# A change to a kernel

A Trainium2 kernel in raw Bass. Each change is traced through the code before it is run; then its result is given, and at the end why.

## The inputs

From the reference program:

~~~python
D_MODEL = 2048
BATCH = 1
SEQ = 256
DEPTH = 1
DEC_BATCH = 8
DEC_SEQ = 8
PAST_LEN = 2048
PAGE_SIZE = 128
E_A = D_MODEL // 2
HA = 4
DA = E_A // HA
CHUNK = 128
HB = 4
E_B = D_MODEL // 2
DV = E_B // HB
DK = DV // 2
K_B = HB * DK
GATE_RANK = 16
GATE_TAU = 16.0
GLA_CHUNK = 16
PLE_DIM = 256
EPS = 1e-6
SPLIT_SIZES = (E_A, E_A, E_A, K_B, K_B, E_B, E_B, GATE_RANK, D_MODEL, D_MODEL)
N_IN = sum(SPLIT_SIZES)
kernel_name = "hybrid_gmlp_gla_gated_merge_step"
_drawn_inputs = setup_inputs
def setup_inputs(seed: int = 0) -> dict:
    key = jax.random.key(seed)
    ks = jax.random.split(key, 20)
    f32 = jnp.float32
    nrm = lambda k, shape, scale: jax.random.normal(k, shape, f32) * scale
    return {
        "x_prompt": nrm(ks[0], (BATCH, SEQ, D_MODEL), 1.0),
        "x_sample": nrm(ks[1], (DEC_BATCH, DEC_SEQ, D_MODEL), 1.0),
        "p_prompt": nrm(ks[2], (DEPTH, BATCH, SEQ, PLE_DIM), 1.0),
        "p_sample": nrm(ks[3], (DEPTH, DEC_BATCH, DEC_SEQ, PLE_DIM), 1.0),
        "state_gla": nrm(ks[4], (DEPTH, DEC_BATCH, HB, DK, DV), 0.5),
        "g_pre": 1.0 + nrm(ks[5], (DEPTH, D_MODEL), 0.05),
        "w_in": nrm(ks[6], (DEPTH, D_MODEL, N_IN), D_MODEL ** -0.5),
        "g_v": 1.0 + nrm(ks[7], (DEPTH, E_A), 0.05),
        "w_s": nrm(ks[8], (DEPTH, HA, CHUNK, CHUNK), CHUNK ** -0.5),
        "b_s": 1.0 + nrm(ks[9], (DEPTH, HA, CHUNK), 0.1),
        "w_a2": nrm(ks[10], (DEPTH, GATE_RANK, K_B), GATE_RANK ** -0.5),
        "b_a": nrm(ks[11], (DEPTH, K_B), 0.1),
        "g_o": 1.0 + nrm(ks[12], (DEPTH, HB, DV), 0.05),
        "w_pa": nrm(ks[13], (DEPTH, E_A, D_MODEL), E_A ** -0.5),
        "w_pb": nrm(ks[14], (DEPTH, E_B, D_MODEL), E_B ** -0.5),
        "w_o": nrm(ks[15], (DEPTH, D_MODEL, D_MODEL), D_MODEL ** -0.5),
        "g_post": 1.0 + nrm(ks[16], (DEPTH, D_MODEL), 0.05),
        "w_pg": nrm(ks[17], (DEPTH, D_MODEL, D_MODEL), D_MODEL ** -0.5),
        "w_pe": nrm(ks[18], (DEPTH, PLE_DIM, D_MODEL), PLE_DIM ** -0.5),
    }
def setup_inputs(seed=0):
    import zlib
    import numpy as np
    out = dict(_drawn_inputs(seed))
    spreads = {}
    factors = {}
    for name, (base, spread) in spreads.items():
        noise = np.random.default_rng([zlib.crc32(name.encode()), seed]).standard_normal(out[name].shape)
        drawn = base * np.exp(spread * noise) if base else spread * noise
        out[name] = __import__('jax').numpy.asarray(drawn.astype(out[name].dtype))
    for name, factor in factors.items():
        out[name] = (out[name] * factor).astype(out[name].dtype)
    return out
~~~

## The kernel

This version passes the check below. Parts that the changes do not touch are left out, as marked.

~~~python
from contextlib import ExitStack, contextmanager
import concourse.bass as bass
import numpy as np
from concourse import mybir
F32, F32R, I32 = mybir.dt.float32, mybir.dt.float32r, mybir.dt.int32
ACT = mybir.ActivationFunctionType
ALU = mybir.AluOpType
P = 128
D = 2048
SEQ, CHUNK = 256, 128
DEC_B, DEC_L = 8, 8
DEC = DEC_B * DEC_L
T = SEQ + DEC
EA = EB = D // 2
HA, HB = 4, 4
WAVE = 4
DV, DK = EB // HB, EB // HB // 2
RANK, TAU, EPS = 16, 16.0, 1e-6
PLE = 256
KX = D // P
KE = EA // P
UK = 8
BLK = 32
NBLK = SEQ // BLK
MID = BLK // 2 - 1
GRP = BLK // DEC_L
# ... lines 27 to 30 left out
S_VA = S_ZB + KE
S_ZA = S_VA + KE
# ... lines 33 to 40 left out
C_ID, C_ONE, C_ATT, C_ATS, C_RESET = 0, P, 2 * P, 3 * P, 3 * P + DEC
C_LOWER = C_RESET + T
C_CONSTS = C_LOWER + 1
class Tally:
    def __init__(self, sem, value=0):
        self.sem, self.base, self.k = sem, value, 0
    @property
    def value(self):
        return self.base + self.k
    def up(self, ins):
        ins.then_inc(self.sem, 1)
        self.k += 1
    def next(self, eng, n=1):
        self.k += n
        eng.wait_ge(self.sem, self.value)
# ... lines 56 to 66 left out
def build(nc, A, O):
    ctx = ExitStack()
    with ctx:
        XC = 8
        XB = KX // XC
        def sem(name):
            return ctx.enter_context(nc.semaphore(name))
        KB = 1024
# ... lines 75 to 78 left out
        def at(name, off, shape, dtype=F32):
            assert off + int(np.prod(shape[1:])) * 4 <= total, name
            return nc.alloc_sbuf_tensor_at(name, shape, dtype, offset=start + off)
        W0, XG0, M0, Y0, X0, C0 = 0, 48 * KB, 88 * KB, 128 * KB, 168 * KB, 188 * KB
        TB = T * 4
# ... lines 84 to 94 left out
        slot = HB * TB
# ... lines 96 to 102 left out
        k_256 = at("k_256", M0 + 2 * slot, [P, HB, SEQ])
        k_sb = at("k", M0 + 3 * slot, [P, HB, T])
        q_mid = at("q_mid", M0 + 4 * slot, [P, HB, T])
        k_mid = at("k_mid", M0 + 5 * slot, [P, HB, T])
        q_dec = at("q_dec", M0 + 6 * slot, [P, HB, T])
        wa2 = at("w_a2_sb", M0 + 7 * slot, [P, HB * DK])
        alr = at("a_lr", M0 + 7 * slot + 2 * KB, [P, T])
        alr_hi = at("a_lr_hi", M0 + 6 * slot, [P, T], F32R)
        alr_hl = at("a_lr_hi_and_lo", M0 + 6 * slot + TB, [P, T], F32R)
        wa_hi = at("w_a2_hi", M0 + 4 * slot, [P, HB * DK], F32R)
        wa_lo = at("w_a2_lo", M0 + 4 * slot + 2 * KB, [P, HB * DK], F32R)
        q_64 = at("q_64", M0 + 7 * slot, [P, HB, 2, 64])
        q_128 = at("q_128", M0 + 7 * slot + 2 * KB, [P, HB, P])
        v_parts = at("v_parts", M0 + 4 * slot, [DEC, 2, EB], F32R)
        k_parts = at("k_parts", M0 + 6 * KB, [DEC, 2, HB * DK], F32R)
        k_ts = at("k_tokens_dec", M0 + 3 * slot, [DEC, HB * DK])
        o_sb = at("o", M0 + 2 * slot, [P, KE, T])
        q_x = at("q_among_zeros", M0 + 7 * slot, [P, HB, DEC_B, BLK])
        oq = at("o_old_states", M0 + 5 * slot + 2 * TB, [P, DEC_B // GRP, DV])
        za_gate = at("za_gate", M0, [P, KE, T])
        va_t = at("va_tokens", Y0 + 28 * KB, [P, 2, EA])
        wb = at("w_s_dec_rows", Y0 + 21 * KB, [P, DEC_L + 1, KE, DEC_L])
        sp_part = at("spatial_dec_part", Y0 + 15 * KB, [P, KE, DEC])
        ws_0 = at("w_s_t_0", M0 + 7 * slot, [P, HA, CHUNK])
# ... lines 127 to 134 stand in the diff
        kx_t = at("k_stacked_rows", Y0 + 8 * KB, [P, DEC_B, DK], F32R)
        v_ts = at("v_tokens_dec", Y0 + 12 * KB, [DEC, EB])
        att_s = at("att_dec", Y0 + 16 * KB, [DEC, HB, DEC])
        st = at("state", Y0 + 17 * KB, [P, KE, DK])
        v_t = at("v_tokens", Y0 + 20 * KB, [P, 2, EB])
        v_hi = at("v_tokens_hi", M0 + 12 * KB, [P, KE, 2, P], F32R)
        v_lo = at("v_tokens_lo", Y0 + 20 * KB, [P, 2, EB], F32R)
        ak = at("att_and_kd", Y0 + 28 * KB, [P, 2, HB, SEQ + DK])
        ak_hi_0 = at("att_and_kd_hi_0", M0, [P, HB, SEQ + DK], F32R)
        ak_hi_1 = [at(f"att_and_kd_hi_1{n}", o, [P, HB // 2, P + DK], F32R) for n, o in enumerate((Y0 + 18 * KB, M0 + 28 * KB))]
        AK_PARTS = ((0, 0, HB, ak_hi_0), (1, 0, HB // 2, ak_hi_1[0]), (1, HB // 2, HB, ak_hi_1[1]))
        ak_lo = at("att_and_kd_lo", Y0 + 28 * KB, [P, 2, HB, SEQ + DK], F32R)
        wr_raw = at("w_alr_raw", Y0 + 23 * KB, [P, KX, BLK])
        wr = at("w_alr_scaled", Y0 + 25 * KB, [P, KX, BLK])
# ... lines 149 to 156 stand in the diff
        x_sb = at("x_sb", X0, [P, KX, T])
        v_sb = at("v_b", X0, [P, KE, T])
        va_sb = at("v_a", X0, [P, KE, T])
        sp_sb = at("spatial", X0, [P, KE, T])
        zb_gate = at("zb_gate", X0 + 10 * KB, [P, KE, T])
        mo_sb = at("mo", X0, [P, KX, T])
        off = C0
        small = {}
        for name, shape in (("params", [P, C_PARAMS]), ("consts", [P, C_CONSTS]), ("w_s_t", [P, HA, CHUNK]),
                            ("b_s_sb", [P, HA, CHUNK]), ("decays", [P, HB, 2 * NBLK + 8]),
                            ("r_tok", [P, T]), ("tmp", [P, 4, T]), ("sig", [P, 2, T]), ("warm", [P, 8])):
            if name == "tmp":
                last_parts = at("last_squares_parts", off + 2 * TB, [P, 2, T], F32R)
            small[name] = at(name, off, shape)
            off += -(-int(np.prod(shape[1:])) * 4 // 32) * 32
        ones_r = at("ones_r", off, [P, P], F32R)
        par, con, wst, bs = (small[n] for n in ("params", "consts", "w_s_t", "b_s_sb"))
        decays, r_tok, tmp, sig = (small[n] for n in ("decays", "r_tok", "tmp", "sig"))
        ident, ones = con[:, C_ID:C_ID + P], con[:, C_ONE:C_ONE + P]
# ... lines 176 to 178 left out
            return x[:, :, SEQ:T].rearrange("p h (b t) -> p b h t", t=DEC_L)
        bank = [ctx.enter_context(nc.psum_tensor(f"bank{b}", [P, 512], F32)) for b in range(8)]
        VT_STEPS = {S_V + 5: (0, 4), S_V + 7: (4, 2), S_ZB: (6, 2), S_ZB + 2: (8, 8), S_ZB + 5: (16, 8), S_ZB + 6: (24, 8)}
        KT_STEPS = {S_ZB + 3: (0, 8), S_ZB + 4: (8, 8)}
# ... lines 183 to 189 stand in the diff
        Q_BANKS = (6, 7, 0, 1)
        NORM_BANK = 3
        x_loaded = [sem(f"x_loaded{c}") for c in range(XC)]
        x_first, w_first = sem("x_first_loaded"), sem("w_first_loaded")
# ... lines 194 to 209 left out
        sq_ready, last_squared = sem("sq_ready"), sem("last_squared")
        o_squared = sem("o_squared")
        sum_done = sem("sum_done")
        var_ready = sem("var_ready")
        r_ready = sem("r_ready")
        r_stored, r_spread = sem("r_heads_stored"), sem("r_o_loaded")
# ... lines 216 to 225 left out
        rows_stored, rows_loaded = sem("rows_stored"), sem("rows_loaded")
        op_done, op_copied = sem("o_and_state_done"), sem("o_and_state_copied")
        vp_hi, vp_lo = sem("v_tokens_rounded"), sem("v_tokens_split")
        ak_rounded, ak_split = sem("att_and_kd_rounded"), sem("att_and_kd_split")
# ... lines 230 to 236 stand in the diff
        wb_loaded, sp_dec_ready = sem("w_s_dec_rows_loaded"), sem("sp_dec_ready")
        samples_gated = sem("samples_gated")
        sp_done, sp_read = sem("sp_done"), sem("sp_read")
        s0_loaded = [sem(f"s0_loaded{b}") for b in range(DEC_B)]
        s0_stored = [sem(f"s0_stored{b}") for b in range(DEC_B)]
        st_stored, cv_stored = sem("st_stored"), sem("cv_stored")
# ... lines 243 to 247 left out
        m_full, m_rounded, m_split = sem("m_full"), sem("m_rounded"), sem("m_split")
        p_loaded, p_rounded, p_split = sem("p_loaded"), sem("p_rounded"), sem("p_split")
        xr_loaded = [sem(f"xr_loaded{c}") for c in range(4)]
        pe_read, last_kept, last_done = sem("pe_read"), sem("last_kept"), sem("last_done")
# ... lines 252 to 258 stand in the diff
        @block.sync
        def _(sp):
            def load_x(c):
# ... lines 262 to 268 left out
            for k in (2, 3):
                half = slice(WAVE * (k % 2), WAVE * (k % 2) + WAVE)
                sp.dma_start(x_sb[:, k:k + 1, :], A["x_t"][:, k:k + 1, :]).then_inc(x_third if k == 2 else x_loaded[1], 16)
                sp.dma_start(raw[:, 1, half], A["w_units"][1][:, half]).then_inc(w_third if k == 2 else raw_loaded[1], 16)
# ... lines 273 to 278 left out
            for u in range(4, 8):
                sp.wait_ge(lo_ready, u - 3)
                load_unit(u)
                if u == 5:
                    for dst, name in ((con, "consts"), (wa2, "w_a2_rows"), (wst, "w_s_t"), (bs, "b_s_rows")):
                        sp.dma_start(dst[:], A[name]).then_inc(consts_loaded, 16)
            def store_part(part, twin):
                sp.dma_start(v_rows[:, twin, part], v_parts[:, part, :].bitcast(F32)).then_inc(rows_stored, 16)
                sp.dma_start(k_rows[:, part, twin], k_parts[:, part, :].bitcast(F32)).then_inc(rows_stored, 16)
            def load_rows(h):
                rows = slice(BLK * h, BLK * h + BLK)
# ... lines 290 to 316 left out
        def _(act):
            sig_t, m_full_t, out_t = Tally(sig_done), Tally(m_full), Tally(out_ready)
            def copy_o_and_state(i):
                act.wait_ge(op_done, i + 1)
                act.activation(o_sb[:, i, 0:SEQ], bank[OP_BANKS[i]][:, 0:SEQ], ACT.Copy).then_inc(op_copied, 1)
                act.activation(st[:, i, :], bank[OP_BANKS[i]][:, SEQ:SEQ + DK], ACT.Copy).then_inc(op_copied, 1)
            def split_hi(s, i=None, halves=(0, 1)):
                for half in halves:
# ... lines 325 to 329 left out
                    act.activation(whi[:, q], raw[:, q], ACT.Copy).then_inc(hi_ready, 1)
# ... lines 331 to 333 left out
            act.activation(small["warm"][0:1, 1:2], ak[0:1, 1, 0, P:P + 1], ACT.Copy).then_inc(tables_loaded, 1)
            for c in range(XC):
                for k in (2 * c, 2 * c + 1):
# ... lines 337 to 343 left out
                    if k:
                        act.activation(xhi[:, k, :], x_sb[:, k, :], ACT.Copy, scale=col(C_GPRE, k)).then_inc(x_rounded, 1)
                    if k in (0, 2):
                        act.wait_ge(w_third if c else w_first, 16)
                        act.activation(whi[:, c, 0:WAVE], raw[:, c, 0:WAVE], ACT.Copy).then_inc(hi_half, 1)
                    if k in (1, 3):
                        act.wait_ge(raw_loaded[c], 16)
                        act.activation(whi[:, c, WAVE:UK], raw[:, c, WAVE:UK], ACT.Copy).then_inc(hi_ready, 1)
                if c > 1:
# ... lines 353 to 355 left out
                    act.activation(whi[:, c % 4], raw[:, c % 4], ACT.Copy).then_inc(hi_ready, 1)
                act.activation(squares[:, 2 * c:2 * c + 2, :], x_sb[:, 2 * c:2 * c + 2, :], ACT.Square).then_inc(squared, 1)
            def root(n, out, x):
                act.wait_ge(var_ready, n)
                act.activation(out, x, ACT.Sqrt).then_inc(r_ready, 1)
            for s in range(S_K + 2, S_V):
                split_hi(s)
                if s == S_K + 3:
                    act.wait_ge(consts_loaded, 16 * 4)
                    act.wait_ge(sq_ready, 1)
                    act.activation(wa_hi[:], wa2[:], ACT.Copy).then_inc(wa_rounded, 1)
# ... lines 367 to 372 left out
            for t, s in enumerate(range(S_V, S_ZB)):
                split_hi(s)
                if t == 1:
                    act.wait_ge(spans_ready, 4)
                    act.activation(q_dec[:], cum[:], ACT.Exp, scale=1 / TAU).then_inc(exps_ready, 1)
                    act.activation(k_mid[:], q_mid[:], ACT.Exp, scale=-1 / TAU).then_inc(exps_ready, 1)
                if t == 2:
                    act.wait_ge(exps_ready, 2)
                    act.activation(q_mid[:], q_mid[:], ACT.Exp, scale=1 / TAU).then_inc(exps_ready, 1)
                    act.activation(k_dec[:], k_dec[:], ACT.Exp, scale=1 / TAU).then_inc(exps_ready, 1)
# ... lines 383 to 387 left out
            def finish(b):
                act.wait_ge(st_ready, HB * (b + 1))
# ... lines 390 to 399 left out
            for t, s in enumerate(range(S_ZB, S_VA)):
# ... lines 401 to 405 left out
                if t == 0:
                    act.wait_ge(att_done, 1)
                    act.wait_ge(att_masked, 3)
                    for sub in range(2):
                        r0, r1 = 2 * BLK * sub, 2 * BLK * sub + BLK
                        part = bank[6][:, 0:P].rearrange("p (h t) -> p h t", h=HB)
                        for c in range(2):
                            act.activation(ak[r0:r1, c, :, P * c + r1:P * c + r1 + BLK], part[r0 + BLK * c:r1 + BLK * c],
                                           ACT.Copy).then_inc(att_copied, 1)
                    part = bank[7][:, 0:2 * P].rearrange("p (h t) -> p h t", h=HB)
# ... lines 416 to 420 left out
                if t == 2:
                    act.wait_ge(vts_ready, 2 * (P // BLK))
                    act.activation(v_parts[:, 0, :], v_ts[:], ACT.Copy).then_inc(parts_hi, 1)
                    act.wait_ge(kts_ready, 2 * (P // BLK))
                    act.activation(k_parts[:, 0, :], k_ts[:], ACT.Copy).then_inc(parts_hi, 1)
# ... lines 426 to 437 left out
            for c, s in enumerate(range(S_VA, S_ZA)):
                if c == 0:
# ... lines 440 to 444 left out
                    act.wait_ge(op_copied, 2 * KE)
                    act.dma_start(O["st_prompt"].rearrange("i v d -> v i d"), st[:]).then_inc(st_stored, 16)
                split_hi(s)
                if c == 2:
                    act.wait_ge(st_stored, 16)
                    load_s0(4)
                    act.dma_start(wb[:], A["w_s_dec_rows"]).then_inc(wb_loaded, 16)
                if c == 0:
                    act.wait_ge(q_zeroed, 1)
                    for n in range(GRP):
                        act.activation(q_x[:, :, n::GRP, DEC_L * n:DEC_L * n + DEC_L],
                                       q_dec[:, :, SEQ:T].rearrange("p h (b t) -> p h b t", t=DEC_L)[:, :, n::GRP, :],
                                       ACT.Copy).then_inc(q_ready, 1)
# ... lines 458 to 464 left out
                    load_s0(7)
                if c >= 2:
                    finish(c - 2)
            for b, s in enumerate(range(S_ZA, S_U)):
# ... lines 469 to 505 stand in the diff
            act.wait_ge(cv_stored, 16)
            for j, s in enumerate(range(S_U, S_GATE)):
                split_hi(s)
                act.wait_ge(y_full, j + 1)
                act.activation(yhi[0][:, j, :], tmp[:, 2 + j % 2, :], ACT.Copy).then_inc(y_rounded, 1)
                act.wait_ge(yb_full, j + 1)
                act.activation(yhi[1][:, j, :], o_sb[:, j, :], ACT.Copy, scale=col(C_GO, j)).then_inc(y_rounded, 1)
            with repeat(act, KX // 2, {sig_t: 4, m_full_t: 2}) as i:
                for b in range(2):
                    for g in range(3):
                        n = 3 * b + g
                        for half in range(2):
                            q = 2 * (n % 2) + half
                            turn = 16 * ((S_GATE + n + 2) // 2 + 1)
                            used = 2 * (S_GATE + n + 2) + half - 3
                            act.wait_ge(raw_loaded[q], 48 * i + turn)
                            act.wait_ge(units_used, 12 * i + used)
                            act.activation(whi[:, q], raw[:, q], ACT.Copy).then_inc(hi_ready, 1)
                        if g < 2:
                            act.wait_ge(acc_read, 6 * i + (S_GATE + n + 1))
                            sig_t.up(act.activation(sig[:, g, :], tmp[:, g, :], ACT.Sigmoid))
                        else:
                            m_full_t.next(act)
                            act.activation(mhi[:, 2 * i + b, :], tmp[:, 2, :], ACT.Copy).then_inc(m_rounded, 1)
# ... lines 530 to 536 left out
            act.activation(p_hi[:], p_raw[:], ACT.Copy).then_inc(p_rounded, 1)
# ... lines 538 to 543 left out
            act.activation(tmp[:, 0, :], bank[(S_WO + KX - 1) % 2][:, 0:T], ACT.Square).then_inc(last_squared, 1)
# ... lines 545 to 548 left out
            def round_h(k):
                act.wait_ge(h_full, k + 1)
                act.activation(mhi[:, k, :], h_sb[:, k, :], ACT.Copy).then_inc(h_rounded, 1)
            for n in range(4):
                act.wait_ge(units_used, 2 * S_PE + n + 1)
                for c in range(4 if n < 3 else 3):
                    act.activation(pe_out[:, 4 * n + c, :], bank[PE_BANKS[n][c]][:, 0:T], ACT.Copy).then_inc(pe_read, 1)
                if n == 3:
                    act.activation(last_hi[:], whi[:, 3, UK - PLE // P:UK].bitcast(F32), ACT.Copy).then_inc(last_kept, 1)
# ... lines 558 to 562 left out
                act.activation(whi[:, n], raw[:, n], ACT.Copy).then_inc(hi_ready, 1)
            round_h(6)
            round_h(7)
            for c in range(4, KX // 2):
# ... lines 567 to 569 left out
                act.activation(whi[:, q], raw[:, q], ACT.Copy).then_inc(hi_ready, 1)
# ... lines 571 to 600 left out
        def _(dve):
            own = Tally(dve_own)
# ... lines 603 to 606 left out
            st_t = Tally(st_ready)
            def then(ins):
                own.up(ins)
                dve.wait_ge(dve_own, own.value)
            def low(q, ready, used):
# ... lines 612 to 619 stand in the diff
                dve.wait_ge(units_used, 2 * s + 2 if i is None else by * i + (2 * s + 2))
            def variance(out, src, n):
                then(dve.tensor_scalar(out, src, 1.0 / n, EPS, ALU.mult, ALU.add))
                dve.reciprocal(out, out).then_inc(var_ready, 1)
            dve.wait_ge(par_loaded, 16)
            def add_squares(c):
                dve.wait_ge(squared, c + 1)
                then(dve.tensor_tensor(squares[:, 0:2, :], squares[:, 0:2, :], squares[:, 2 * c:2 * c + 2, :], ALU.add))
# ... lines 628 to 660 left out
            def add_in_parts(parts, total, x, y):
                own.up(dve.tensor_tensor(parts[:, 0, :], x, y, ALU.add))
                then(dve.tensor_tensor(total, x, y, ALU.add))
                return dve.tensor_tensor(parts[:, 1, :], total, parts[:, 0, :].bitcast(F32), ALU.subtract)
            add_in_parts(sq_parts, squares[:, 4, :], squares[:, 0, :], squares[:, 1, :]).then_inc(sq_ready, 1)
            dve.wait_ge(consts_loaded, 16 * 4)
            dve.tensor_copy(ones_r[:], ones).then_inc(ones_set, 1)
# ... lines 668 to 678 left out
            for s in range(S_K + 2, S_V):
# ... lines 680 to 682 left out
                if s == S_K + 3:
                    dve.wait_ge(sum_done, 1)
                    variance(tmp[:, 0, :], bank[5][:, 0:T], D)
                    dve.wait_ge(r_ready, 1)
# ... lines 687 to 689 left out
                    dve.scalar_tensor_tensor(alr_hl[:, :], alr_hi[:, :].bitcast(F32), con[:, C_LOWER:C_LOWER + 1],
                                             alr[:, :], ALU.mult, ALU.add).then_inc(alr_ready, 1)
# ... lines 692 to 700 left out
                if s == S_Q + 2:
# ... lines 702 to 704 left out
                    dve.wait_ge(dve_own, own.value)
                    dve.scalar_tensor_tensor(cum[:], k_dec[:], -1.0, k_dec[:], ALU.mult, ALU.min)\
                       .then_inc(absneg_ready, 1)
                if s == S_Q + 3:
# ... lines 709 to 713 left out
                    dve.wait_ge(dve_own, own.value)
# ... lines 715 to 734 left out
            def gla_inputs(t):
# ... lines 736 to 753 left out
                elif t == 5:
# ... lines 755 to 757 left out
                    dve.wait_ge(dve_own, own.value)
# ... lines 759 to 763 left out
            def k_dec_to_tokens(n):
                ct, pf = n // 4, n % 4
                rows, to = slice(BLK * ct, BLK * ct + BLK), slice(BLK * pf, BLK * pf + BLK)
                dve.transpose(k_ts[rows, :].rearrange("p (h f) -> p h f", f=DK)[:, :, to],
                              k_dec[to, :, SEQ + BLK * ct:SEQ + BLK * ct + BLK]).then_inc(kts_ready, 1)
            def v_dec_to_tokens(n):
                ct, pf = n // 4, n % 4
                rows, to = slice(BLK * ct, BLK * ct + BLK), slice(BLK * pf, BLK * pf + BLK)
                dve.transpose(v_ts[rows, :].rearrange("p (i f) -> p i f", f=P)[:, :, to],
                              v_sb[to, :, SEQ + BLK * ct:SEQ + BLK * ct + BLK]).then_inc(vts_ready, 1)
            def v_to_tokens(n):
                tiles, ct, pf = slice(4 * (n // 16), 4 * (n // 16) + 4), n // 4 % 4, n % 4
                rows, to = slice(BLK * ct, BLK * ct + BLK), slice(BLK * pf, BLK * pf + BLK)
# ... lines 777 to 779 left out
            def some_v_to_tokens(s):
                if s in VT_STEPS:
                    first, n = VT_STEPS[s]
                    dve.wait_ge(acc_read, S_V + 4 if first + n <= 16 else S_V + KE)
                    for m in range(first, first + n):
                        v_to_tokens(m)
            for t, s in enumerate(range(S_V, S_ZB)):
# ... lines 787 to 793 left out
                if t >= 6:
                    dve.wait_ge(dve_own, own.value)
# ... lines 796 to 803 left out
            def k_to_tokens(n):
                ct, pf = n // 4, n % 4
                rows, to = slice(BLK * ct, BLK * ct + BLK), slice(BLK * pf, BLK * pf + BLK)
# ... lines 807 to 809 left out
            for t, s in enumerate(range(S_ZB, S_VA)):
                split_lo(s)
                gate_input(s, t)
                if t == 0:
                    dve.wait_ge(att_zeroed, 3)
                    dve.wait_ge(att_done, 1)
                    for c in range(2):
                        for g in range(4):
                            b0, b1 = BLK * g, BLK * g + BLK
# ... lines 819 to 833 left out
                if s in KT_STEPS:
                    first, n = KT_STEPS[s]
# ... lines 836 to 838 left out
            def new_state(b):
                dve.wait_ge(kv_done, b + 1)
                dve.wait_ge(oq_done, b + 1)
                for h in range(HB):
                    kv = bank[4 + h][:, DV * (b % 2):DV * (b % 2) + DV]
                    st_t.up(dve.scalar_tensor_tensor(s0[b][:, h, :], s0[b][:, h, :],
                                                     decays[:, h, DDEC + b:DDEC + b + 1], kv, ALU.mult, ALU.add))
            def va_to_tokens(n):
                tiles = slice(4 * (n // 16), 4 * (n // 16) + 4)
                pf, ct = n // 4 % 4, n % 4
                rows, to = slice(BLK * pf, BLK * pf + BLK), slice(BLK * ct, BLK * ct + BLK)
                x = va_sb[rows, tiles, 0:SEQ].rearrange("p i (c t) -> p i c t", t=BLK)[:, :, ct::4, :]
                dst = va_t[to, :, :].rearrange("p c (i f) -> p i c f", f=P)
                dve.transpose(dst[:, tiles, :, rows], x).then_inc(vat_ready, 1)
# ... lines 853 to 857 left out
            for c, s in enumerate(range(S_VA, S_ZA)):
                if c >= 2:
                    new_state(c - 2)
                some_to_tokens(c)
                split_lo(s)
                sums(s)
                acc_t.up(dve.tensor_tensor(va_sb[:, c, :], bank[s % 2][:, 0:T], r, ALU.mult))
            cv_s = cv[:].rearrange("p i (b s) -> p i b s", s=DEC_L)
            sum_s = sp_sb[:, :, SEQ:T].rearrange("p i (b t) -> p i b t", t=DEC_L)
            part_s = sp_part[:].rearrange("p i (b t) -> p i b t", t=DEC_L)
            def spatial_dec(positions):
                for n in positions:
                    x = cv_s[:, :, :, n:n + 1].to_broadcast([P, KE, DEC_B, DEC_L - n])
                    w = wb[:, n, :, n:].unsqueeze(2).to_broadcast([P, KE, DEC_B, DEC_L - n])
                    if n == 0:
                        then(dve.tensor_tensor(sum_s, x, w, ALU.mult))
# ... lines 874 to 895 stand in the diff
                if b >= 4:
                    dve.wait_ge(sp_done, b // 2 - 1)
                    for c in range(2):
                        i = 2 * (b - 4) + c
                        h = i // 2
                        dve.scalar_tensor_tensor(sp_sb[:, i, 0:SEQ].rearrange("p (c t) -> p c t", t=CHUNK),
                                                 bank[SP_BANKS[i]][:, 0:SEQ].rearrange("p (c t) -> p c t", t=CHUNK), col(C_GV, i),
                                                 bs[:, h:h + 1, :].to_broadcast([P, 2, CHUNK]), ALU.mult, ALU.add)\
# ... lines 904 to 910 left out
                if b == 6:
                    spatial_dec(range(5, DEC_L))
                    dve.tensor_tensor(sum_s, sum_s, wb[:, DEC_L].unsqueeze(2).to_broadcast([P, KE, DEC_B, DEC_L]), ALU.add)\
                       .then_inc(sp_dec_ready, 1)
            def y_low(j):
                dve.wait_ge(y_rounded, 2 * j + 1)
                dve.tensor_tensor(ylo[0][:, j, :], tmp[:, 2 + j % 2, :], yhi[0][:, j, :].bitcast(F32), ALU.subtract)\
# ... lines 918 to 923 left out
            for j, s in enumerate(range(S_U, S_GATE)):
# ... lines 925 to 932 left out
                dve.wait_ge(acc_read, acc_t.value)
                dve.tensor_tensor(tmp[:, 2 + j % 2, :], tmp[:, j % 2, :], za_gate[:, j, :], ALU.mult).then_inc(y_full, 1)
# ... lines 935 to 939 left out
            with repeat(dve, KX // 2, {acc_t: 6, sig_t: 4, own: 2, m_full_t: 2, m_round_t: 2}) as i:
                for b in range(2):
# ... lines 942 to 952 left out
                    dve.wait_ge(acc_read, acc_t.value)
# ... lines 954 to 958 left out
            def wo_sums(s, i=None, j=None):
# ... lines 960 to 963 left out
                if s == S_WO + KX - 1:
                    dve.wait_ge(last_squared, 1)
                    dve.wait_ge(sq_ready, 3)
                    add_in_parts(last_parts, tmp[:, 1, :], tmp[:, 0, :], sig[:, 0, :]).then_inc(sum_last, 1)
# ... lines 968 to 979 left out
            dve.wait_ge(sum_done, 4)
# ... lines 981 to 983 left out
            dve.reciprocal(r_tok[:, :], r_tok[:, :]).then_inc(var_ready, 1)
# ... lines 985 to 988 left out
            def h_add(k):
# ... lines 990 to 992 left out
                dve.tensor_tensor(h_sb[:, k, :], h_sb[:, k, :], mo_sb[:, k, :], ALU.add).then_inc(h_full, 1)
# ... lines 994 to 997 left out
            dve.wait_ge(acc_read, acc_t.value)
            dve.wait_ge(r_ready, 4)
# ... lines 1000 to 1015 left out
            def output(j, b, pe_j=None):
                sig_t.next(dve)
                acc_t.up(dve.tensor_tensor(tmp[:, b, :], sig[:, b, :], pe_out[:, j, :] if pe_j is None else pe_j, ALU.mult))
                dve.wait_ge(acc_read, acc_t.value)
                out_t.up(dve.tensor_tensor(pe_out[:, j, :], tmp[:, b, :], h_sb[:, j, :], ALU.add))
                dve.wait_ge(out_ready, out_t.value)
            for j in range(2):
                split_lo(S_PG + 2 + j)
            for j in range(WAVE):
                output(j, j % 2)
            with repeat(dve, KX // 2 - 3, {sig_t: 2, acc_t: 2, out_t: 2}) as i:
                for b in range(2):
                    split_lo(S_PG + WAVE + b, i)
# ... lines 1029 to 1033 left out
        def _(pool):
            own = Tally(pool_own)
            def then(ins):
                own.up(ins)
                pool.wait_ge(pool_own, own.value)
            for x in (ak[:, 1, :, P:SEQ], ak[:, 0, :, 0:P], att_s[:]):
                pool.memset(x, 0.0).then_inc(att_zeroed, 1)
            pool.wait_ge(consts_loaded, 16 * 4)
            pool.affine_select(out=wst[:], in_=wst[:], compare_op=ALU.is_ge, fill=0.0, base=0,
                               pattern=[[0, HA], [1, CHUNK]], channel_multiplier=-1).then_inc(ws_masked, 1)
            def add_squares(x, first, last):
# ... lines 1045 to 1056 stand in the diff
            def split_v(first, n):
                pool.wait_ge(vp_hi, first // 4 + 1)
                x = v_t[:, :, P * first:P * (first + n)].rearrange("p c (i f) -> p c i f", f=P)
                lo = v_lo[:, :, P * first:P * (first + n)].rearrange("p c (i f) -> p c i f", f=P)
                hi = v_hi[:, first:first + n].rearrange("p i c f -> p c i f")
# ... lines 1062 to 1082 left out
                if t == 5:
                    split_v(0, 4)
                    split_att_and_kd(3, SEQ, SEQ + DK)
            pool.wait_ge(rows_stored, 16 * 8)
# ... lines 1087 to 1105 stand in the diff
                        pool.wait_ge(sp_dec_ready, 1)
                        pool.tensor_tensor(za_gate[:, :, SEQ:T], za_gate[:, :, SEQ:T], sp_sb[:, :, SEQ:T], ALU.mult)\
                            .then_inc(samples_gated, 1)
                    pool.wait_ge(sp_read, 2 * (b - 3))
                    pool.wait_ge(gate_ready, KE + b + 1)
# ... lines 1111 to 1119 stand in the diff
            with repeat(pool, KX - 3, {own: 2}) as i:
                pool.wait_ge(acc_read, i + (S_WO + 2))
                then(pool.tensor_tensor(sig[:, 1, :], mo_sb[:, i + 1, :], mo_sb[:, i + 1, :], ALU.mult))
                then(pool.tensor_tensor(sig[:, 0, :], sig[:, 0, :], sig[:, 1, :], ALU.add))
            pool.wait_ge(acc_read, S_WO + KX - 1)
            then(pool.tensor_tensor(sig[:, 1, :], mo_sb[:, KX - 2, :], mo_sb[:, KX - 2, :], ALU.mult))
            pool.tensor_tensor(sig[:, 0, :], sig[:, 0, :], sig[:, 1, :], ALU.add).then_inc(sq_ready, 1)
        @block.tensor
        def _(pe):
            def product(acc, q, hi, lo, k0, first, last, used=True, wait_k=None):
                for k in range(UK):
# ... lines 1131 to 1133 left out
                    pe.matmul(acc, h, hi[:, k0 + k, :], start=first and k == 0, stop=False)
# ... lines 1135 to 1148 left out
            def sum_parts(acc, parts):
                pe.matmul(acc, ones_r[:], parts[:, 0, :], start=True, stop=False)
                return pe.matmul(acc, ones_r[:], parts[:, 1, :], start=False, stop=True)
            def sum_partitions(acc, x):
                return pe.matmul(acc, ones, x, start=True, stop=True)
# ... lines 1154 to 1194 left out
            pe.wait_ge(sq_ready, 1)
            pe.wait_ge(ones_set, 1)
            sum_parts(bank[5][:, 0:T], sq_parts).then_inc(sum_done, 1)
# ... lines 1198 to 1260 left out
            def sequences(b0):
                for b in (b0, b0 + 1):
                    for h in range(HB):
                        rows = slice(BLK * h, BLK * h + BLK)
                        m = pe.matmul(bank[4 + h][:, DV * (b % 2):DV * (b % 2) + DV], kx_t[rows, b, :], vx_t[rows, b, :],
                                      start=True, stop=True)
                    m.then_inc(kv_done, 1)
                if b0 == 0:
                    for g in range(2):
                        for h in range(HB):
                            pe.matmul(bank[2 + g][BLK * h:BLK * h + BLK, 0:DV],
                                      att_s[BLK * g:BLK * g + BLK, h, BLK * g:BLK * g + BLK],
                                      v_ts[BLK * g:BLK * g + BLK, DV * h:DV * h + DV], start=True, stop=False,
                                      skip_group_check=True)
                for b in (b0, b0 + 1):
                    pe.wait_ge(s0_loaded[b], 16)
                    for h in range(HB):
# ... lines 1278 to 1283 stand in the diff
                step(s, xhi, xlo)
                if c == 1:
                    pe.wait_ge(rows_loaded, 16 * 2 * HB)
                    pe.wait_ge(vts_ready, 2 * (P // BLK))
                    pe.wait_ge(q_ready, GRP)
                if c % 2:
                    if c > 1:
                        pe.wait_ge(st_ready, HB * (c - 1))
# ... lines 1292 to 1324 stand in the diff
                                          (wst if t else ws_0)[:, i // 2, :], start=True, stop=True)
                    m.then_inc(sp_done, 1)
            for j, s in enumerate(range(S_U, S_GATE)):
                step(s, xhi, xlo)
            with repeat(pe, KX // 2, {}) as i:
                for b in range(2):
# ... lines 1331 to 1335 left out
                    for half in range(2):
                        ready(2 * s + half, i, 12)
                        product(bank[2 + half][:, 0:T], 2 * (s % 2) + half, yhi[half], ylo[half], 0, True, True)
# ... lines 1339 to 1344 left out
            for n in range(4):
# ... lines 1346 to 1348 left out
                for c in range(4 if n < 3 else 3):
                    if n == 0 and c == 3:
                        pe.wait_ge(sum_last, 1)
                        pe.wait_ge(ones_set, 1)
                        sum_parts(bank[NORM_BANK][:, 0:T], last_parts).then_inc(sum_done, 1)
# ... lines 1354 to 1394 left out
def constants():
# ... lines 1396 to 1401 left out
    c[:, C_ATS:C_ATS + DEC] = np.tile((s // DEC_L == t // DEC_L) & (t >= s), (P // DEC, 1))
# ... lines 1403 to 1407 left out
def kernel(**inputs):
# ... lines 1409 to 1418 left out
    at = [0]
    def add(w, c):
# ... lines 1421 to 1423 left out
    def add_wave(w, cols):
        for u in range(KX // 2):
            rows = w[2 * u * P:2 * (u + 1) * P].reshape(2, P, -1)
# ... lines 1427 to 1478 left out
~~~

## The check

Each version is built for the chip and then run in the instruction-level simulator with its race detector on. The run must end, and the outputs must be finite and agree with the reference within bounds. A version can fail by a data race, a semaphore race, a deadlock, NaN or inf, wrong values, a read of memory that it has not written, or a refusal by the build. The simulator fills memory that was never written with NaN and refuses most reads of bytes that still belong to an earlier tile.

## Change 1, to the kernel above

~~~diff
--- before.py
+++ after.py
@@ -127,8 +127,8 @@
         cv = at("v_new", M0 + 7 * slot + 2 * KB, [P, KE, DEC])
         v_sq = at("v_sq", M0 + 5 * slot, [P, T])
         v_sum = at("v_sum", M0 + 5 * slot + TB, [P, T])
-        r_o = at("r_o", M0 + 6 * slot, [P, HB, T])
-        r_heads = at("r_heads", M0 + 5 * slot, [P, T])
+        r_o = at("r_o", M0 + 6 * slot, [P, HB, SEQ])
+        r_heads = at("r_heads", M0 + 39 * KB, [P, SEQ])
         mhi = at("m_hi", M0, [P, KX, T], F32R)
         mlo = at("m_lo", M0 + 20 * KB, [P, KX, T], F32R)
         vx_t = at("v_stacked_rows", Y0, [P, DEC_B, DV], F32R)
@@ -149,8 +149,8 @@
         places = [at(f"state_dec{n}", o, [P, HB, DV]) for n, o in
                   enumerate((M0 + 4 * slot, M0, M0 + 4 * KB, Y0 + 17 * KB, Y0 + 24 * KB, M0 + 6 * slot))]
         s0 = [places[n] for n in (0, 1, 2, 4, 3, 5, 0, 4)]
-        o_sq = at("o_sq", Y0, [P, HB, 2, T])
-        o_sum = at("o_sum", Y0 + 10 * KB, [P, HB, T])
+        o_sq = at("o_sq", M0 + 8 * KB, [P, 2, SEQ])
+        o_sum = at("o_sum", Y0 + 36 * KB, [P, HB, SEQ])
         yhi = [at(n, Y0 + o * KB, [P, KE, T], F32R) for n, o in (("ya_hi", 0), ("yb_hi", 20))]
         ylo = [at(n, Y0 + o * KB, [P, KE, T], F32R) for n, o in (("ya_lo", 10), ("yb_lo", 30))]
         h_sb = at("h", Y0, [P, KX, T])
@@ -183,7 +183,8 @@
         OP_BANKS = (0, 2, 3, 4, 5, 6, 7, 1)
         PE_BANKS = ((4, 5, 6, 7), (0, 1, 2, 3), (4, 5, 6, 7), (0, 1, 2, 3))
         VAT_STEPS = (0, 0, 0, 0, 4, 4, 4, 4, 0, 3, 5, 5, 3)
-        O_NORM = S_ZA + 5
+        R_VA, R_OS = 2 * DEC, 2 * DEC + 2
+        OT_STEPS = {5: (0, 6), 6: (6, 4), 7: (10, 6)}
         D64, D128, DDEC = NBLK, NBLK + 4, NBLK + 5
         PG_BANKS = (4, 5, 6, 7)
         SP_BANKS = (2, 3, 5, 6, 7, 4, 2, 3)
@@ -230,7 +231,8 @@
         q_zeroed, q_ready = sem("q_zeroed"), sem("q_among_zeros_ready")
         oq_done, oq_copied = sem("o_old_states_done"), sem("o_old_states_copied")
         kv_done, st_ready = sem("kv_done"), sem("st_ready")
-        o_done, o_copied = sem("o_done"), sem("o_copied")
+        o_turned, os_squared = sem("o_turned"), sem("o_samples_squared")
+        vs_split = sem("va_squares_split")
         ws_masked = sem("ws_masked")
         va_normed, vat_ready = sem("va_normed"), sem("vat_ready")
         ws_scaled = sem("ws_scaled")
@@ -252,7 +254,7 @@
         sum_last, hn_ready, h_full, h_rounded, h_split = sem("sum_last"), sem("hn_ready"), sem("h_full"), sem("h_rounded"), sem("h_split")
         out_ready, out_stored = sem("out_ready"), sem("out_stored")
         dve_own, act_own, pool_own = sem("dve_own"), sem("act_own"), sem("pool_own")
-        r_rows = nc.dram_tensor("r_rows", (HB, T), F32, kind="Internal").ap()
+        r_rows = nc.dram_tensor("r_rows", (HB, SEQ), F32, kind="Internal").ap()
         v_rows = nc.dram_tensor("v_rows", (DEC_B, 2, 2, DEC_L, EB), F32, kind="Internal").ap()
         k_rows = nc.dram_tensor("k_rows", (DEC_B, 2, 2, DEC_L, HB * DK), F32, kind="Internal").ap()
         block = ctx.enter_context(nc.Block())
@@ -469,37 +471,34 @@
                 if b == 0:
                     act.wait_ge(oq_done, DEC_B)
                     for g in range(2):
-                        act.activation(oq[:, g, :], bank[2 + g][:, 0:DV], ACT.Copy).then_inc(oq_copied, 1)
+                        act.activation(oq[:, g, :], bank[2 + g][:, 0:DV], ACT.Square, accum_out=small["warm"][:, 4 + g:5 + g])\
+                           .then_inc(os_squared, 1)
                 split_hi(s)
-                if b == 0:
-                    root(2, tmp[:, 2, 0:DEC + 2], tmp[:, 2, 0:DEC + 2])
+                if b == 1:
+                    root(2, r_heads[:, :], r_heads[:, :])
+                    root(3, tmp[:, 3, DEC:2 * DEC + 4], tmp[:, 3, DEC:2 * DEC + 4])
                     act.wait_ge(ws_masked, 1)
-                    act.wait_ge(r_ready, 2)
+                    act.wait_ge(os_squared, 2)
+                    act.wait_ge(r_ready, 3)
                     for n, dst in enumerate((ws_0, wst)):
-                        act.activation(dst[:], wst[:], ACT.Copy, scale=tmp[:, 2, DEC + n:DEC + n + 1]).then_inc(ws_scaled, 1)
+                        act.activation(dst[:], wst[:], ACT.Copy, scale=tmp[:, 3, R_VA + n:R_VA + n + 1]).then_inc(ws_scaled, 1)
+                    for g in range(2):
+                        act.activation(oq[:, g, :], bank[2 + g][:, 0:DV], ACT.Copy, scale=tmp[:, 3, R_OS + g:R_OS + g + 1])\
+                           .then_inc(oq_copied, 1)
+                    act.dma_start(r_rows, r_heads[0:P:BLK, :]).then_inc(r_stored, 16)
                 sigmoid(s)
                 if b == 0:
                     finish(6)
                 if b == 1:
-                    act.wait_ge(o_done, 1)
-                    part = bank[3][:, :].rearrange("p (i g h t) -> p i h g t", i=2, g=2, h=HB)
-                    for i in range(2):
-                        act.activation(o_sb[:, i::2, SEQ:T].rearrange("p h (g t) -> p h g t", g=2), part[:, i],
-                                       ACT.Copy).then_inc(o_copied, 1)
-                if b == 1:
                     finish(7)
-                if b == 2:
+                if b == 3:
                     act.wait_ge(va_normed, 1)
                     act.dma_start(O["cv"].rearrange("i p t -> p i t"), cv[:]).then_inc(cv_stored, 16)
-                if s == O_NORM:
-                    root(3, r_heads[:, :], r_heads[:, :])
-                    act.wait_ge(r_ready, 3)
-                    act.dma_start(r_rows, r_heads[0:P:BLK, :]).then_inc(r_stored, 16)
-                if s == O_NORM + 1:
+                if b == 6:
                     act.wait_ge(r_stored, 16)
                     act.wait_ge(s0_stored[5], 16)
                     act.dma_start(r_o[:].rearrange("p h t -> p (h t)"), r_rows.rearrange("h t -> (h t)").unsqueeze(0)
-                                  .to_broadcast([P, HB * T])).then_inc(r_spread, 16)
+                                  .to_broadcast([P, HB * SEQ])).then_inc(r_spread, 16)
             act.wait_ge(st_stored, 16)
             for b in range(DEC_B):
                 act.wait_ge(s0_stored[b], 16)
@@ -612,8 +611,8 @@
                 dve.wait_ge(hi_ready, ready)
                 dve.wait_ge(units_used, used)
                 dve.tensor_tensor(wlo[:, q], raw[:, q], whi[:, q].bitcast(F32), ALU.subtract).then_inc(lo_ready, 1)
-            def split_lo(s, i=None):
-                for half in range(2):
+            def split_lo(s, i=None, halves=(0, 1)):
+                for half in halves:
                     u = 2 * (s + 2) + half
                     low(2 * (s % 2) + half, *((u + 1, u - 3) if i is None else (4 * i + (u + 1), 4 * i + (u - 3))))
             def sums(s, i=None, by=4):
@@ -874,22 +873,49 @@
                     else:
                         then(dve.tensor_tensor(part_s[:, :, :, n:], x, w, ALU.mult))
                         then(dve.tensor_tensor(sum_s[:, :, :, n:], sum_s[:, :, :, n:], part_s[:, :, :, n:], ALU.add))
+            def norm_columns():
+                own.up(dve.tensor_scalar(tmp[:, 2, :], bank[4][:, 0:T], 1.0 / EA, EPS, ALU.mult, ALU.add))
+                dve.wait_ge(os_squared, 2)
+                then(dve.tensor_scalar(small["warm"][:, 4:6], small["warm"][:, 4:6], 1.0 / DV, EPS, ALU.mult, ALU.add))
+                for ct in range(P // BLK):
+                    rows = slice(BLK * ct, BLK * ct + BLK)
+                    own.up(dve.transpose(tmp[rows, 3, 0:2 * BLK].rearrange("p (c j) -> p c j", c=2),
+                                         tmp[rows, 2, 0:SEQ].rearrange("p (c q t) -> p c q t", c=2, t=BLK)[:, :, ct, :]))
+                dve.reciprocal(tmp[:, 3, DEC:2 * DEC], tmp[:, 2, SEQ:T])
+                dve.wait_ge(dve_own, own.value)
+                dve.reciprocal(tmp[:, 3, R_VA:R_VA + 2], tmp[:, 3, 0:2 * BLK:BLK])
+                dve.reciprocal(tmp[:, 3, R_OS:R_OS + 2], small["warm"][:, 4:6]).then_inc(var_ready, 1)
+            def o_to_features(n):
+                h, q = n // 4, n % 4
+                rows, to = slice(BLK * h, BLK * h + BLK), slice(BLK * q, BLK * q + BLK)
+                dve.transpose(o_sb[to, 2 * h:2 * h + 2, SEQ:T].rearrange("p i (g t) -> p i g t", t=BLK),
+                              oq[rows, :, :].rearrange("p g (i q f) -> p i g q f", i=2, f=BLK)[:, :, :, q, :]).then_inc(o_turned, 1)
             for b, s in enumerate(range(S_ZA, S_U)):
-                if b < 2:
-                    new_state(DEC_B - 2 + b)
+                if b == 0:
+                    dve.wait_ge(sum_done, 2)
+                    variance(r_heads[:, :], bank[3][:, SEQ:2 * SEQ], DV)
+                    new_state(DEC_B - 2)
                 if b < 5:
                     some_to_tokens(KE + b)
-                split_lo(s)
+                split_lo(s, halves=(0,))
                 if b == 0:
-                    dve.wait_ge(sum_done, 2)
-                    variance(tmp[:, 2, 0:DEC + 2], bank[2][:, 0:DEC + 2], EA)
+                    new_state(DEC_B - 1)
+                split_lo(s, halves=(1,))
+                if b == 1:
+                    dve.wait_ge(sum_done, 3)
+                    norm_columns()
                 gate_input(s, KE + b)
-                if s == O_NORM:
-                    dve.wait_ge(sum_done, 3)
-                    variance(r_heads[:, :], bank[4][:, 0:T], DV)
-                if b == 1:
-                    dve.wait_ge(r_ready, 2)
-                    then(dve.tensor_tensor(cv[:], va_sb[:, :, SEQ:T], tmp[:, 2, 0:DEC].unsqueeze(1).to_broadcast([P, KE, DEC]),
+                if b == 0:
+                    dve.wait_ge(sq_ready, 2)
+                    add_in_parts(last_parts, v_sum[:, :], v_sum[:, :], v_sq[:, :]).then_inc(vs_split, 1)
+                if b in OT_STEPS:
+                    first, n = OT_STEPS[b]
+                    dve.wait_ge(oq_copied, 2)
+                    for m in range(first, first + n):
+                        o_to_features(m)
+                if b == 2:
+                    dve.wait_ge(r_ready, 3)
+                    then(dve.tensor_tensor(cv[:], va_sb[:, :, SEQ:T], tmp[:, 3, DEC:2 * DEC].unsqueeze(1).to_broadcast([P, KE, DEC]),
                                            ALU.mult))
                     dve.tensor_tensor(cv[:], cv[:], par[:, C_GV:C_GV + KE].unsqueeze(2).to_broadcast([P, KE, DEC]), ALU.mult)\
                        .then_inc(va_normed, 1)
@@ -1045,12 +1071,12 @@
                 if first:
                     then(pool.tensor_tensor(v_sum[:, :], x, x, ALU.mult))
                 else:
-                    then(pool.tensor_tensor(v_sq[:, :], x, x, ALU.mult))
-                    add = pool.tensor_tensor(v_sum[:, :], v_sum[:, :], v_sq[:, :], ALU.add)
+                    square = pool.tensor_tensor(v_sq[:, :], x, x, ALU.mult)
                     if last:
-                        add.then_inc(sq_ready, 1)
+                        square.then_inc(sq_ready, 1)
                     else:
-                        then(add)
+                        then(square)
+                        then(pool.tensor_tensor(v_sum[:, :], v_sum[:, :], v_sq[:, :], ALU.add))
             def gate(n, out):
                 pool.wait_ge(sig_done, n + 1)
                 pool.tensor_tensor(out, tmp[:, n % 2, :], sig[:, n % 2, :], ALU.mult).then_inc(gate_ready, 1)
@@ -1087,19 +1113,18 @@
             for c in range(KE):
                 pool.wait_ge(acc_read, S_VA + c + 1)
                 add_squares(va_sb[:, c, :], c == 0, c == KE - 1)
+                if 2 <= c < 2 + HB:
+                    h = c - 2
+                    pool.wait_ge(op_copied, 2 * KE)
+                    if h:
+                        pool.wait_ge(o_squared, h)
+                    o_h = o_sb[:, 2 * h:2 * h + 2, 0:SEQ]
+                    then(pool.tensor_tensor(o_sq[:], o_h, o_h, ALU.mult))
+                    pool.tensor_tensor(o_sum[:, h, :], o_sq[:, 0, :], o_sq[:, 1, :], ALU.add).then_inc(o_squared, 1)
             for b in (1, 2):
                 pool.wait_ge(s0_stored[b], 16)
             for b in range(KE):
                 gate(KE + b, za_gate[:, b, :])
-                if b == 1:
-                    pool.wait_ge(o_copied, 2)
-                    pool.wait_ge(st_stored, 16)
-                if 1 <= b <= 2:
-                    for h in (2 * b - 2, 2 * b - 1):
-                        o_h = o_sb[:, 2 * h:2 * h + 2, :]
-                        then(pool.tensor_tensor(o_sq[:, h], o_h, o_h, ALU.mult))
-                        add = pool.tensor_tensor(o_sum[:, h, :], o_sq[:, h, 0, :], o_sq[:, h, 1, :], ALU.add)
-                        add.then_inc(o_squared, 1)
                 if b >= 4:
                     if b == KE - 1:
                         pool.wait_ge(gate_ready, 2 * KE)
@@ -1111,9 +1136,10 @@
                     for i in (2 * b - 8, 2 * b - 7):
                         pool.tensor_tensor(za_gate[:, i, 0:SEQ], za_gate[:, i, 0:SEQ], sp_sb[:, i, 0:SEQ], ALU.mult)\
                             .then_inc(branch_gated, 1)
+            pool.wait_ge(o_turned, HB * (P // BLK))
             for j in range(KE):
                 pool.wait_ge(r_spread, 16)
-                then(pool.tensor_tensor(o_sb[:, j, :], o_sb[:, j, :], r_o[:, j // 2, :], ALU.mult))
+                then(pool.tensor_tensor(o_sb[:, j, 0:SEQ], o_sb[:, j, 0:SEQ], r_o[:, j // 2, :], ALU.mult))
                 pool.tensor_tensor(o_sb[:, j, :], o_sb[:, j, :], zb_gate[:, j, :], ALU.mult).then_inc(yb_full, 1)
             pool.wait_ge(acc_read, S_WO + 1)
             then(pool.tensor_tensor(sig[:, 0, :], mo_sb[:, 0, :], mo_sb[:, 0, :], ALU.mult))
@@ -1278,6 +1304,11 @@
                         m = pe.matmul(bank[2 + b // GRP][BLK * h:BLK * h + BLK, 0:DV], q_x[:, h, b, :],
                                       s0[b][:, h, :], start=False, stop=b % GRP == GRP - 1, skip_group_check=True)
                     m.then_inc(oq_done, 1)
+                if b0 == DEC_B - 2:
+                    pe.wait_ge(o_squared, HB)
+                    for h in range(HB):
+                        m = pe.matmul(bank[3][BLK * h:BLK * h + BLK, SEQ:2 * SEQ], ones[:, 0:BLK], o_sum[:, h, :], start=True, stop=True)
+                    m.then_inc(sum_done, 1)
             for c, s in enumerate(range(S_VA, S_ZA)):
                 if c < 2:
                     pe.wait_ge(op_copied, 2 * KE if c else 2)
@@ -1292,33 +1323,18 @@
                     sequences(c - 1)
             for b, s in enumerate(range(S_ZA, S_U)):
                 step(s, xhi, xlo)
-                if b == 0:
-                    pe.wait_ge(sq_ready, 2)
-                    pe.wait_ge(oq_copied, 2)
-                    sum_partitions(bank[2][:, 0:DEC], v_sum[:, SEQ:T])
-                    for t in range(2):
-                        m = pe.matmul(bank[2][:, DEC + t:DEC + t + 1], v_sum[:, P * t:P * t + P], ones[:, 0:1], start=True,
-                                      stop=True)
-                    m.then_inc(sum_done, 1)
-                    for i in range(2):
-                        for g in range(2):
-                            m = pe.transpose(bank[3][:, P * (2 * i + g):P * (2 * i + g) + P], oq[:, g, P * i:P * i + P], ident)
-                    m.then_inc(o_done, 1)
-                if b == 4:
-                    pe.wait_ge(o_squared, HB)
+                if b == 1:
+                    pe.wait_ge(vs_split, 1)
                     pe.wait_ge(st_ready, HB * DEC_B)
-                    for h in range(HB):
-                        m = pe.matmul(bank[4][BLK * h:BLK * h + BLK, 0:T], ones[:, 0:BLK], o_sum[:, h, :], start=True,
-                                      stop=True)
-                    m.then_inc(sum_done, 1)
+                    sum_parts(bank[4][:, 0:T], last_parts).then_inc(sum_done, 1)
                 if b in (4, 6):
                     if b == 4:
+                        pe.wait_ge(st_ready, HB * DEC_B)
+                        pe.wait_ge(oq_copied, 2)
                         pe.wait_ge(vat_ready, sum(VAT_STEPS))
                         pe.wait_ge(ws_scaled, 2)
-                        pe.wait_ge(o_copied, 2)
                     else:
                         pe.wait_ge(sp_read, 2)
-                        pe.wait_ge(var_ready, 3)
                     for i in range(2 * (b - 4), 2 * (b - 4) + 4):
                         for t in range(2):
                             m = pe.matmul(bank[SP_BANKS[i]][:, P * t:P * t + P], va_t[:, t, P * i:P * i + P],
~~~

### Trace

1. Hunks in order.
- `r_o` becomes [P,HB,SEQ]; `r_heads` [P,SEQ] moves to M0+39K.
- `o_sq` [P,2,SEQ] at M0+8K; `o_sum` [P,HB,SEQ] at Y0+36K.
- `O_NORM` goes; `R_VA`=128, `R_OS`=130, `OT_STEPS` come.
- Semaphores: `o_turned`, `os_squared`, `vs_split` replace `o_done`, `o_copied`.
- `r_rows` (HB,SEQ).
- ACT: Square of bank 2/3 into `oq` with `accum_out` in `warm[:,4:6]`; roots 2 and 3, scaled copies and the `r_rows` store at b=1; cv store at b=3; spread at b=6.
- `split_lo` gains `halves`.
- DVE: `norm_columns`, `o_to_features`, `variance(r_heads)` from bank 3 at b=0, `add_in_parts(last_parts, ...)`.
- Pool: the last add moves to DVE; o squares move into the VA loop; wait `o_turned`.
- PE: head sums into `bank[3][..., SEQ:2*SEQ]` in `sequences(6)`; `sum_parts(bank[4])` at b=1.

2. Addresses. T=320, TB=1280, slot=5120. `cv` starts at M0+35840+2048=37888, size 2048, ends at 39936=39K. `r_heads` fills 39936..40960, ending at Y0. `q_x` starts at 35840, size 4·8·32·4=4096, ends at 39936. Nothing touches `r_heads`. `o_sq` is M0+8192..10240: `places[2]` ends at 8192, `o_sb` begins at 10240. It lies in `za_gate` rows 6 and 7 (from 7680), which Pool writes later through `gate`, behind `sig_done` waits. `k_parts` (M0+6K..10K) is stored before `pool.wait_ge(rows_stored, 128)`. These close.

3. `o_sum` is Y0+36K..40K, part of `ak`/`ak_lo` (Y0+28K, size 2·4·384·4=12K); `va_t` ends at 36K. Are the matmuls reading `ak_lo` finished? `pool.wait_ge(op_copied, 16)` follows `op_done` 8 through `copy_o_and_state`. The same wait covers `ak_hi_0` and the writes of `o_sb[:, :, 0:SEQ]`. Pool's reuse of `o_sq` is guarded by `o_squared>=h`.

4. Counts. `sum_done`: 1 (x), 2 (heads, end of `sequences(6)`), 3 (`sum_parts`, b=1), 4 (last), matching `wait_ge(sum_done, 4)`. `var_ready`: 2 from `variance(r_heads)`, 3 from `norm_columns`; both sit on the DVE queue, which the Trainium skill (PSUM — Partial Sum Buffer) calls strict FIFO. `r_ready` 2 and 3 come from the two roots. `sq_ready` 2 is now the last square, 3 stays the mo sum. `o_turned`: 6+4+6=16=HB·4. All agree.

5. Bank 3 at b=0. ACT runs
`act.wait_ge(oq_done, DEC_B)` then Square on `bank[2][:,0:DV]` (g=0) and `bank[3][:,0:DV]` (g=1).
On PE, `oq_done` reaches 8 on the last q matmul of b=7. Then follow `pe.wait_ge(o_squared, HB)` and four matmuls into `bank[3][32h:32h+32, 256:512]`, covering all four quadrants. ACT waits on nothing else: no `sum_done>=2` precedes the Square. PE does not wait for `os_squared`. Does `o_squared` order them? It comes from Pool at c=2..5 and depends on `acc_read` and `op_copied`, not on ACT's Squares. So the PE writes to bank 3 and ACT's read of bank 3 are unordered. The columns are disjoint, but the same skill page says a different address in one bank × quadrant still collides. In time, the four fp32 matmuls of 256 columns start right after `oq_done`, and ACT reaches g=1 one short activation later, so real overlap is plausible.

6. Bank 3, second pair. DVE at b=0: `dve.wait_ge(sum_done, 2)`, then `tensor_scalar(r_heads, bank[3][:, 256:512], ...)`. ACT's g=1 Square reads `bank[3][:, 0:256]`. `os_squared` is first waited by DVE inside `norm_columns` at b=1. ACT's Square does not wait for `var_ready`. A ScalarE read with a VectorE read on one bank × quadrant also collides by that page. This pair is unordered too. The later scaled copies at b=1 follow `r_ready>=3`, hence both engines' accesses, and are clean.

7. Written-bits. `start=True` of the head sums clears bank 3's bits after the q group stopped at b=7 (`b % GRP == 3`); matmuls run in program order, and data in columns 0:256 stays readable. No accumulation follows. Values are unaffected.

8. Overwrite of `oq` by the Square. `oq` is at M0+25600+2560, after `v_sq` and `v_sum` (25600..28160). Same moment as the old Copy. The rewrite at b=1 waits `os_squared>=2`. `accum_out` into `warm[:,4:6]` is read by DVE after `os_squared>=2`; whether the accumulation starts from zero is not printed, and the Trainium skill does not say.

9. `norm_columns`. `own.up(tensor_scalar(tmp[:,2,:], bank[4]...))` is completed by the following `then`, whose wait covers own's full count. Transposes: block ct takes partitions 32ct.., tokens 128c+32ct+t, so partition 32ct+t column 32c holds that token's variance; columns 0 and 32 are read by `0:64:32` after `wait_ge(dve_own)`. The reciprocals fill columns 64:128, 128:130, 130:132, exactly root 3's range 64:132. Only the last carries `var_ready`; order on the FIFO queue covers the two before it. Bank 4's last prior readers, `new_state(7)`, are covered by `st_ready>=32`.

10. `last_parts` aliases `tmp[:,2:4]`. DVE writes them at b=0; PE reads them after `vs_split`; DVE overwrites after `sum_done>=3`. In `add_in_parts(last_parts, v_sum, v_sum, v_sq)` the first add reads `v_sum` and the second writes it in place with no wait between: a same-engine write after read. In the other calls `total` differs from `x`. A detector could object here; this is weaker than step 5. `gate_input` uses `tmp[:, n%2]` by `gate`'s lines, rows 0 and 1.

11. Deadlock? ACT at b=1: `split_hi(S_ZA+1)`, then root 3 needs `norm_columns`, which needs PE's step S_ZA+1 and `sum_parts`. Those units were rounded two steps earlier. `vs_split` needs Pool's c=7 square, before Pool's `s0_stored` waits. DVE's `split_lo(S_ZA+1)` precedes and ACT's `split_hi` precedes the roots. `st_ready` 32 arrives at DVE b=0. `finish(7)` moves no dependency backward. No cycle shows.

12. Removed waits. `o_copied` on PE b=4 is replaced by `oq_copied>=2`, guarding banks 2 and 3; that also follows `var_ready>=3`, so bank 4's read is covered without the old `var_ready` wait. The `r_rows` DMA follows `r_ready>=3`. `cv` at b=2 aliases `q_x`, finished at `oq_done` 8 before `os_squared`. `o_to_features` writes `o_sb[..., SEQ:T]` with 32×32 blocks from SBUF `oq`, layout feature 128i+32q+f to tile 2h+i; source quadrant h, destination quadrant q, and the four-dimensional patterns are new for the builder. `oq` is later overwritten by `mlo`, behind `yb_full` and `o_turned`.

13. Weighing. Counts, addresses and values hold. Steps 5 and 6 leave bank 3 touched by PE, ACT and DVE with no semaphore between them, on every schedule, at the end of `sequences(6)`. The doubt is whether the detector treats disjoint columns of one bank as conflicting. The in-place add of step 10 comes later and is only possible; a build refusal of the 4-D transpose or `accum_out` is a lesser chance. Forecast: a PSUM bank conflict on bank 3.

Verdict before the run: it fails with a data race (chance of passing: 27 in 100).

### Result

The version failed with a data race.

~~~text
PsumBankConflict: PSUM bank conflict (core 0): Activation READ(bank3) and the earlier PE WRITE(bank3) both use PSUM bank 3, partitions 0-31, and nothing orders them: the earlier instruction is PE instruction #1752 and engine Activation is only synchronized with PE instructions through #1751.
Prior Instruction I-4432 :  PE Matmult wait:S[o_squared]>=4 out=[dt.float32@bank3_set+256:[[512, 32], [1, 256]]] in=[dt.float32@o_sum_120_set:[[1024, 128], [1, 256]], dt.float32@consts_133_set+128:[[769, 128], [1, 32]]] start_tensor_calc=True stop_tensor_calc=True tile_size=(128, 32) tile_position=(0, 0) 
Current Instruction I-680 : ACT Activation out=[dt.float32@o_old_states_85_set+256:[[512, 128], [1, 256]], dt.float32@warm_141_set+5:[[8, 128], [1, 1]]] in=[dt.float32@bank3_set:[[512, 128], [1, 256]], 0, 1, 0] func=ActivationFunctionType.Square  update:S[o_samples_squared]++1
~~~

## Trying a fix

Step 5 found it: PE #1752, the first head sum into `bank[3]` columns 256:512, against ACT's Square of `bank[3][:, 0:DV]`, synchronized only through #1751. PE must wait for `os_squared` 2 before those sums; through `sum_done` that also orders step 6's DVE read.

~~~diff
--- before.py
+++ after.py
@@ -1307,4 +1307,5 @@
                 if b0 == DEC_B - 2:
                     pe.wait_ge(o_squared, HB)
+                    pe.wait_ge(os_squared, 2)
                     for h in range(HB):
                         m = pe.matmul(bank[3][BLK * h:BLK * h + BLK, SEQ:2 * SEQ], ones[:, 0:BLK], o_sum[:, h, :], start=True, stop=True)
~~~

Both Squares now end before PE writes bank 3, and DVE's `variance(r_heads)` follows through `sum_done` 2. The new wait should close no cycle: the Squares need only `oq_done` 8, which PE gives first, and ACT's earlier work ends with `finish(5)`, which needs only state 5. No count or address moves. A fault hidden behind this one, such as step 10's in-place add or the new transposes, remains the main risk, so passing is likelier than not. Chance of passing: 68 in 100.

The patched version passed the check.

The run confirms that `pe.wait_ge(os_squared, 2)` removes the reported conflict and closes no cycle, since the run ended; the patched version was not run on a chip. It cures the fault: PE writes the head sums into bank 3 only after both Squares. It gives up the overlap of the head sums, and of PE work queued behind them, with the Squares. The forecast's "needs only state 5" rests partly on left-out lines of `finish`.

## Why change 1 failed

The Trainium skill (PSUM — Partial Sum Buffer) gives the rule: two engines must be ordered per bank × quadrant, even at disjoint columns. The earlier kernel read bank 3 behind the same `oq_done` wait; there PE's next write to it, the transposes, stood behind `pe.wait_ge(oq_copied, 2)`. A chip would be harmed whenever the accesses overlap: by that page the run ends with status 1004 and colliding reads mostly return wrong data (not run).

The trace in hindsight. Step 5 decided it and named the reported pair. The message does not name step 6's pair of ACT and DVE; in the patched version `sum_done` 2 orders it.

Step 2 is false in "Nothing touches `r_heads`": `mlo` spans M0+20K..40K (16·320·4=20480 bytes) and covers M0+39K..40K; its writes are left out, and it did not cause this failure. Step 12 is false in calling the four-dimensional transpose patterns new: `va_to_tokens` already passes such patterns, `dst[:, tiles, :, rows]` and `x`, to `dve.transpose`. Step 13 overstates in "no semaphore between them": DVE's read of bank 3 did follow PE's writes through `dve.wait_ge(sum_done, 2)`; the unordered pairs were PE with ACT and ACT with DVE.

The patched version keeps step 10's in-place add, `accum_out` and the four-dimensional transposes, so build and detector accept them; for the chip this is not run.

Steps 3 (the increments of `op_done`), 10 (`gate_input`) and 11 (`step`, `split_hi`) rested on left-out lines.

To carry over. When a change adds an access to a PSUM bank that another engine still reads or writes, even in other columns, list every engine touching that bank × quadrant and find the semaphore ordering each pair. A wait on the matmul just before the new one does not cover it.
